# A change to a kernel

A Trainium2 kernel in raw Bass. Each change is traced through the code before it is run; then its result is given, and at the end why.

## The inputs

From the reference program:

~~~python
D_MODEL = 1024
BATCH = 1
SEQ = 256
DEPTH = 1
HEAD_DIM = 64
MIX_WIDTH = D_MODEL
A_WIDTH = D_MODEL // 4
A_HEADS = A_WIDTH // HEAD_DIM
A_DK = HEAD_DIM
A_DV = HEAD_DIM
B_WIDTH = D_MODEL // 2
B_BLOCKS = B_WIDTH // HEAD_DIM
B_CONV = 4
LRU_C = 8.0
C_WIDTH = MIX_WIDTH - A_WIDTH - B_WIDTH
C_HEADS = C_WIDTH // HEAD_DIM
C_DV = HEAD_DIM
C_DK = C_DV // 2
C_GATE_RANK = 16
C_GATE_NORM = 16.0
CHUNK = 64
D_FF = 2688
FFN_CONV = 3
EPS = 1e-6
F_FLOOR = 1e-20
IN_SIZES = (A_HEADS * A_DK, A_HEADS * A_DK, A_HEADS * A_DV, A_HEADS * A_DV,
            B_WIDTH, B_WIDTH,
            C_HEADS * C_DK, C_HEADS * C_DK, C_WIDTH, C_WIDTH, C_GATE_RANK)
IN_SPLITS = tuple(int(s) for s in np.cumsum(IN_SIZES)[:-1])
IN_COLS = int(sum(IN_SIZES))
DEPTH_2 = 2
BLK = 128
GRID_W = 64
WIN_HEADS = 4
WIN_KV_HEADS = 2
WINDOW = 128
MLA_HEADS = 4
MLA_Q_RANK = 256
MLA_KV_RANK = 128
MLA_NOPE = 64
MLA_ROPE = 32
MLA_V = 64
AX_HEADS = 4
AX_KV_HEADS = 2
DIFF_HEADS = 4
DIFF_QK = 32
def setup_inputs(seed=0):
    out = dict(first_inputs(seed))
    for name, value in second_inputs(seed + 1).items():
        if name != "x":
            out[name + "_2"] = value
    return out
def setup_inputs(seed=0):
    import zlib
    import numpy as np
    out = dict(_drawn_inputs(seed))
    spreads = {}
    factors = {'hgrn_norm': 3.765,
     'rg_b_a': 8.0,
     'rg_b_x': 4.866,
     'gla_b_gate': 4.128,
     'gla_norm': 3.719,
     'win_sink_2': 8.0,
     'mla_q_norm_2': 8.0,
     'mla_kv_norm_2': 8.0,
     'ax_q_norm_2': 8.0,
     'ax_k_norm_2': 8.0,
     'diff_subln_2': 8.0}
    for name, (base, spread) in spreads.items():
        noise = np.random.default_rng([zlib.crc32(name.encode()), seed]).standard_normal(out[name].shape)
        drawn = base * np.exp(spread * noise) if base else spread * noise
        out[name] = jnp.asarray(drawn.astype(out[name].dtype))
    for name, factor in factors.items():
        out[name] = (out[name] * factor).astype(out[name].dtype)
    return out
~~~

## The kernel

This version passes the check below. Parts that the changes do not touch are left out, as marked.

~~~python
from contextlib import ExitStack
import numpy as np
import concourse.bass as bass
from concourse import mybir
from concourse.alu_op_type import AluOpType as ALU
F32 = mybir.dt.float32
BF16 = mybir.dt.bfloat16
I32 = mybir.dt.int32
F32R = mybir.dt.float32r
ACT = mybir.ActivationFunctionType
X = mybir.AxisListType.X
P = 128
S = 256
M = S // P
D = 1024
KD = D // P
HALF = 512
# ... lines 18 to 35 left out
WIN_Q, WIN_K, WIN_V = 0, 256, 384
MLA_Q, MLA_KV, MLA_KR = 512, 768, 896
AX_Q, AX_K, AX_V = 928, 1184, 1312
DF_Q, DF_K, DF_V = 1440, 1696, 1952
NOPE, ROPE = 64, 32
DFF2 = 2816
FT2 = DFF2 // P
# ... lines 43 to 53 stand in the diff
FFN_FIRST = [sum(FFN_TILES[:f]) for f in range(len(FFN_TILES))]
TAIL = 4
RING = 4
DOWN_LAG = (2, 1)
T_ORDER = [A_Q, A_F, C_Q, B_X, B_X + 256, B_G, B_G + 256]
TOK_ORDER = [A_I, A_G, C_V, C_G]
CHUNKS = ([("t", 0, j) for j in range(len(T_ORDER))] + [("tok", 0, j) for j in range(len(TOK_ORDER))]
          + [("out", 0, j) for j in range(4)] + [("ffn", 0, j) for j in range(FT1)])
for _l in range(LAYERS):
    CHUNKS += [("ffn", 1 + 2 * _l, j) for j in range(FT2)]
    CHUNKS += [("in2", _l, j) for j in range(len(IN2_CHUNKS))] + [("out2", _l, j) for j in range(4)]
    CHUNKS += [("ffn", 2 + 2 * _l, j) for j in range(FT2)]
CHUNK_NO = {c: i for i, c in enumerate(CHUNKS)}
# ... lines 67 to 69 left out
PAR_AT = {name: sum(n for _, n in PARS[:i]) for i, (name, _) in enumerate(PARS)}
N_PAR = sum(n for _, n in PARS)
GAINS = [("ax_q_norm_2", 64), ("ax_k_norm_2", 64), ("diff_subln_2", 64), ("win_sink_2", 4), ("lam", 128), ("init", 2)]
KINDS = ["win", "ax", "dif", "mla"]
SLOTS = [(kind, m, pr) for kind in KINDS for m in range(M) for pr in range(4 if kind == "dif" else 2)]
UNITS = [(kind, m, pr) for kind in KINDS for m in range(M) for pr in range(2)]
SLOTS_OF = [[v for v in range(len(SLOTS)) if SLOTS[v][:2] == (kind, m) and (SLOTS[v][2] // 2 if kind == "dif" else SLOTS[v][2]) == pr]
# ... lines 77 to 87 left out
OUT_PAIRS = {"out": ((2, 4), (0, 6)), "out2": ((0, 4), (2, 6))}
PROB_RING = 4
# ... lines 90 to 122 left out
        self.sem, self.n, self.at, self.counted = sem, 0, {}, False
    def one(self, event=None, by=1):
        self.n += by
        self.at[event] = self.n
        return by
# ... lines 128 to 134 left out
def program(nc, A, C, out):
    ctx = ExitStack()
    with ctx:
        def sb(name, shape, dt=F32):
            return ctx.enter_context(nc.sbuf_tensor(name, shape, dt))
        bank = [ctx.enter_context(nc.psum_tensor(f"bank{i}", [P, HALF], F32)) for i in range(8)]
# ... lines 141 to 154 left out
        wt_high, wt_low_v, wt_low_p = signal("weights_high"), signal("weights_low_vector"), signal("weights_low_pool")
        dn_high, dn_low = signal("down_high"), signal("down_low")
        t_done, tok_done = signal("feature_product_done"), signal("token_product_done")
# ... lines 158 to 163 left out
        x_added, var_done, dev_done, scale_done = (signal(n) for n in ("x_added", "variance_done", "deviation_done", "scale_done"))
        normed_a, normed_v = signal("normed_scalar"), signal("normed_vector")
        h_turned = signal("h_transposed")
        h_high, h_low = signal("h_high"), signal("h_low")
# ... lines 168 to 195 left out
        st_gu = [sb(f"st_gu{i}", [P, KD * WCOLS]) for i in range(2)]
        hi_gu = [sb(f"hi_gu{i}", [P, KD * WCOLS], F32R) for i in range(2)]
        lo_gu = [sb(f"lo_gu{i}", [P, KD * WCOLS], F32R) for i in range(2)]
        st_dn = [sb(f"st_dn{i}", [P, D]) for i in range(2)]
        x = sb("x", [P, M, D])
        n = sb("n", [P, M, D])
        xT = sb("xT", [P, KD, 2, S], F32R)
        xTh, xTl = xT[:, :, 0, :], xT[:, :, 1, :]
        at_down = -(-nc.sbuf_base // 32) * 32
        hi_out3 = sb("hi_out3", [P, KD * WCOLS], F32R)
        lo_out3 = sb("lo_out3", [P, KD * WCOLS], F32R)
        at_proj = -(-nc.sbuf_base // 32) * 32
        proj = sb("proj", [P, M, IN2])
        def over(name, width, offset):
            return nc.alloc_sbuf_tensor_at(name, [P, width], F32R, offset=offset)
        hi_out2, lo_out2 = over("hi_out2", KD * WCOLS, at_proj), over("lo_out2", KD * WCOLS, at_proj + 4 * KD * WCOLS)
        hi_dn = [over(f"hi_dn{i}", D, (at_down, at_proj)[i // 2] + 4 * D * (i % 2)) for i in range(RING)]
        lo_dn = [over(f"lo_dn{i}", D, (at_down, at_proj)[i // 2] + 4 * (KD * WCOLS + D * (i % 2))) for i in range(RING)]
# ... lines 214 to 219 left out
        zeros = sb("zeros", [P, HALF], BF16)
# ... lines 221 to 224 left out
        gb = sb("gb", [P, 2, D])
# ... lines 226 to 231 left out
        gbo = sb("gbo", [P, M, D])
# ... lines 233 to 256 left out
        def all_partitions(ap1d, width):
            return ap1d.rearrange("(a n) -> a n", a=1).to_broadcast([P, width])
        c = Carve()
        o_tok = n
        ig = proj[:, :, 0:D]
# ... lines 262 to 265 left out
        ks = c(2, 3, S)
        zf = ks[:, 0, 0:2, :]
# ... lines 268 to 272 left out
        sil = n[:, :, HALF:D]
        spl, lb, oml, lbt = c(4), c(2), c(2), c(2)
        lr, wup = c(S), c(P)
        xpv = proj[:, :, D:D + 2 * (S + 4)].rearrange("p m (b s) -> p m b s", b=2)
# ... lines 277 to 280 left out
        wab = [t_[:, :, :].rearrange("p a b -> p (a b)").rearrange("p (b j) -> p b j", b=4) for t_ in (nonlin, act32)]
# ... lines 282 to 306 left out
        gains = c2(sum(width for _, width in GAINS))
        hq = c2(M, 16)
        hr = hq[:, :, 8:16]
        SCALE_A, SCALE_B, SCALE_C, SCALE_D = HD ** -0.5, (NOPE + ROPE) ** -0.5, HD ** -0.5, 32 ** -0.5
        gv, at = {}, 0
        for name, width in GAINS:
            gv[name] = gains[:, at:at + width]
            at += width
        lr_st, lr_hi, lr_lo = (t_[:, 0:KD * LR_RANK] for t_ in (st_dn[0], hi_dn[0], lo_dn[0]))
        wuq3 = st_dn[0][:, 0:768].rearrange("p (k n) -> p k n", k=2)
        wukv2 = st_dn[1][:, 0:HALF]
# ... lines 318 to 321 left out
        v_of = {"win": (proj, PWIN_V), "mla": (n, 768), "ax": (proj, PAX_V), "dif": (proj, PDF_V)}
        om = [gbo[:, m, :] for m in range(M)]
        def slot_smalls(v):
            return [small[:, 4 + PROB_RING * w + v % PROB_RING, 0:2] for w in range(4)]
        def pair_smalls(v):
            at = v % PROB_RING
            return [small[:, 4 + PROB_RING * w + at:4 + PROB_RING * w + at + 2, 0:2] for w in range(4)]
        def prob_bank(u):
            return bank[7 if UNITS[u][0] == "mla" else 3]
# ... lines 331 to 341 stand in the diff
        low_by_pool = {CHUNK_NO["t", 0, 0]} | {CHUNK_NO["out2", l, 1] for l in range(LAYERS)}
        def outside_ring(c):
            kind, _, j = CHUNKS[c]
            return kind in ("out", "out2") and j >= 2 or kind == "in2" and j == 2
        def third_place(c):
            return CHUNKS[c][0] != "in2" and CHUNKS[c][2] == 2
        def high_of(c):
# ... lines 349 to 366 stand in the diff
            if heads is None:
                return [tuple(split_view(t_, c) for t_ in tensors)]
            staged = tensors[0][:, :].rearrange("p (k a b d) -> p b k a d", k=KD, a=heads, b=2)
            kept = [t_[:, :].rearrange("p (k b a d) -> p b k a d", k=KD, a=heads, b=2) for t_ in tensors[1:]]
            return [(staged[:, b], *(t_[:, b] for t_ in kept)) for b in range(2)]
# ... lines 372 to 378 stand in the diff
                return IN2_CHUNKS[j]
            return [({"t": T_ORDER, "tok": TOK_ORDER}[kind][j], width_of(c))]
        def half_source(c, i):
            kind, st, j = CHUNKS[c]
            w = A["w_out"][0] if kind == "out" else A["w_out_2"][st]
            b0 = OUT_PAIRS[kind][j // 2][i]
            return w[b0 * P:(b0 + 2) * P, (j % 2) * HALF:(j % 2 + 1) * HALF].rearrange("(k p) n -> p k n", p=P)
        def pair_source(c, w):
            _, f, j = CHUNKS[c]
# ... lines 388 to 401 left out
        def wait_low(eng, c):
            s = wt_low_p if c in low_by_pool else wt_low_v
            eng.wait_ge(s.sem, s[c])
# ... lines 405 to 415 left out
        def wait_used(eng, c):
            kind, st, j = CHUNKS[c]
            if kind == "ffn":
                eng.wait_ge(up_done.sem, up_done[tile_no(st, j)])
            elif kind == "t" or kind == "in2" and j in FEATURES2:
                eng.wait_ge(t_done.sem, t_done[c, 1 if width_of(c) == WCOLS else 0])
            else:
                eng.wait_ge(tok_done.sem, tok_done[c, 0 if kind == "out2" and j == 0 else 1])
        def hT_quad(t_, m, q):
            return t_[:, 4 * q:4 * q + 4, m * P:(m + 1) * P]
        NORMS = [(1.0, EPS1, False, None), (1.0, EPS1, False, ("out", 0)), (1.0, EPS1, False, ("ffn", 0))]
        for l in range(LAYERS):
            for st in (("ffn", 1 + 2 * l), ("out2", l), ("ffn", 2 + 2 * l)):
# ... lines 429 to 438 left out
        def wait_summed(eng, i, m, h):
# ... lines 440 to 442 left out
            else:
                eng.wait_ge(tok_done.sem, tok_done[CHUNK_NO[kind, st, 2 + h], m])
        def sync_program(sp):
            def load_cols(c):
# ... lines 447 to 449 left out
                if CHUNKS[c][0] in ("out", "out2"):
                    for i in range(2):
                        sp.dma_start(cols_view(st_gu[c % 2], c)[:, 2 * i:2 * i + 2, :], half_source(c, i)).then_inc(ld.sem, ld.dma(c if i else None))
                    return
                for c0, width in pieces_of(c):
                    sp.dma_start(cols_view(st_gu[c % 2], c)[:, :, at:at + width], cols_source(c, c0, width)).then_inc(
                        ld.sem, ld.dma(c if at + width == width_of(c) else None))
                    at += width
# ... lines 458 to 474 left out
            def norm_rows(i):
                sp.wait_ge(normed_v.sem, normed_v[i - 1, 1, 1])
                if i == 2:
                    sp.dma_start(gb[:, 0, :], all_partitions(A["norm_final"], D)).then_inc(norm_rows_loaded.sem, norm_rows_loaded.dma(i))
                else:
                    for w, name in enumerate(("ln_g_2", "ln_b_2")):
                        sp.dma_start(gb[:, w, :], all_partitions(A[name][(i - 3) // 3, (i - 3) % 3], D)).then_inc(
# ... lines 482 to 538 left out
            sp.dma_start(gb[:, 0, :], all_partitions(A["norm_ffn"][0], D)).then_inc(norm_rows_loaded.sem, norm_rows_loaded.dma(1))
            ffn_first_loads(0)
            sp.wait_ge(h_low.sem, h_low[1, 1, 1])
            ffn_loads(0)
            for l in range(LAYERS):
                ffn_first_loads(1 + 2 * l)
                ffn_loads(1 + 2 * l)
                for j in range(len(IN2_CHUNKS)):
# ... lines 547 to 551 left out
                for j in range(2):
                    load_cols(CHUNK_NO["out2", l, j])
                norm_rows(4 + 3 * l)
                for j in range(2, 4):
                    load_cols(CHUNK_NO["out2", l, j])
                ffn_first_loads(2 + 2 * l)
                if l + 1 < LAYERS:
                    sp.wait_ge(h_low.sem, h_low[("mix", l), 1, 1])
                    layer_vectors(l + 1)
                ffn_loads(2 + 2 * l)
            for m in range(M):
                for h in range(2):
                    sp.wait_ge(normed_v.sem, normed_v[LAST, m, h])
                    sp.dma_start(out[0, m * P:(m + 1) * P, h * HALF:(h + 1) * HALF], x[:, m, h * HALF:(h + 1) * HALF]).then_inc(
                        stored.sem, stored.dma((m, h)))
            sp.wait_ge(stored.sem, stored[1, 1])
        def pool_program(pool):
            def weights_low(c):
                pool.wait_ge(wt_high.sem, wt_high[c])
                for staged, high, low in split_views([st_gu[c % 2], high_of(c), low_of(c)], c):
# ... lines 572 to 579 left out
            def k_factors(lev):
# ... lines 581 to 588 left out
                pool.tensor_tensor(ks[:, z], gk, e3, ALU.mult).then_inc(k_decayed.sem, k_decayed.one(lev))
# ... lines 590 to 594 left out
            def axial_gains(l, m):
                axh = proj[:, m, PAX_Q:PAX_Q + 384].rearrange("p (h d) -> p h d", d=HD)
# ... lines 597 to 616 left out
            def axial_rotation(l, m):
                rp = rope[:, m, :].rearrange("p (a b) -> p a b", a=6)
                axh = proj[:, m, PAX_Q:PAX_Q + 384].rearrange("p (h d) -> p h d", d=HD)
# ... lines 620 to 623 left out
            def key_rotation(l, m):
# ... lines 625 to 628 left out
                pool.tensor_copy(mkk[:, m, :, 64:96], bc(proj[:, m, PKR:PKR + 32], 1, 4)).then_inc(own_p.sem, own_p.one())
# ... lines 630 to 647 left out
        def tensor_program(pe):
# ... lines 649 to 659 left out
            def fill(b, count):
                for _ in range(count):
                    pe.matmul(bank[b][:, :], zeros[:, 0:P], zeros[:, :], start=True, stop=True, skip_group_check=True)
            def wait_h(event, m, k):
                if k % 4 == 0:
                    pe.wait_ge(h_low.sem, h_low[event, m, k // 4])
# ... lines 666 to 676 left out
            def t_block(c, z, b, first=False):
                hv, lv = (t_[c % 2][:, :].rearrange("p (k n) -> p k n", k=KD)[:, :, z * P:(z + 1) * P] for t_ in (hi_gu, lo_gu))
                if first:
                    pe.wait_ge(wt_high.sem, wt_high[c])
                    for k in range(KD):
                        if k % 2 == 0:
                            pe.wait_ge(h_high.sem, h_high[0, k // 2])
                        pe.matmul(bank[b][:, 0:S], hv[:, k, :], xTh[:, k, :], start=k == 0, stop=False)
                    for k in range(KD):
                        if k % 2 == 0:
                            pe.wait_ge(h_low.sem, h_low[0, k // 2])
                        pe.matmul(bank[b][:, 0:S], hv[:, k, :], xTl[:, k, :], start=False, stop=False)
                    wait_low(pe, c)
                    for k in range(KD):
                        i = pe.matmul(bank[b][:, 0:S], lv[:, k, :], xTh[:, k, :], start=False, stop=k == KD - 1)
                else:
                    wait_low(pe, c)
                    for k in range(KD):
                        i = mm3(bank[b][:, 0:S], (hv[:, k, :], lv[:, k, :]), (xTh[:, k, :], xTl[:, k, :]), k == 0, k == KD - 1)
                i.then_inc(t_done.sem, t_done.one((c, z)))
            def token_half(c, m, o, event=None):
                hv, lv = cols_view(high_of(c), c), cols_view(low_of(c), c)
                ms_ = slice(m * P, (m + 1) * P)
                wait_low(pe, c)
                for k in range(KD):
                    if event is not None:
                        wait_h(event, m, k)
                    i = mm3(o, (xTh[:, k, ms_], xTl[:, k, ms_]), (hv[:, k, :], lv[:, k, :]), k == 0, k == KD - 1)
                i.then_inc(tok_done.sem, tok_done.one((c, m)))
            def token_chunk(c, out_of):
                for m in range(M):
                    token_half(c, m, out_of(m))
            def gate_up(f, j, event=None):
                g, c = tile_no(f, j), CHUNK_NO["ffn", f, j]
                gate, up = bank[4 + g % 2], bank[6 + g % 2]
                hv, lv = pair_view(high_of(c), c), pair_view(low_of(c), c)
                wait_low(pe, c)
                for w, b, done in ((0, gate, gate_done), (1, up, up_done)):
                    for k in range(KD):
# ... lines 716 to 718 left out
                        pe.matmul(b[:, :], hv[:, w, k, :], xT[:, k, :, :].rearrange("p a b -> p (a b)"), start=k == 0, stop=k == KD - 1,
                                  skip_group_check=True)
                    for k in range(KD):
                        i = pe.matmul(b[:, 0:S], lv[:, w, k, :], xTh[:, k, :], start=False, stop=k == KD - 1, skip_group_check=True)
# ... lines 723 to 729 left out
            def gate_up_tokens(f, j, m, event=None, turned=None):
                g, c = tile_no(f, j), CHUNK_NO["ffn", f, j]
                o = bank[(4, 6)[m] + g % 2][:, 0:S].rearrange("p (w n) -> p w n", w=2)
                hv, lv = pair_view(high_of(c), c), pair_view(low_of(c), c)
                ts = slice(m * P, (m + 1) * P)
                wait_low(pe, c)
                for k in range(KD):
# ... lines 737 to 740 left out
                    i = mm3(o, (xTh[:, k, ts], xTl[:, k, ts]), (hv[:, :, k, :], lv[:, :, k, :]), k == 0, k == KD - 1)
                done = tok_gate_up if m == 0 else up_done
                i.then_inc(done.sem, done.one(g))
            def down(f, j, m):
# ... lines 745 to 749 left out
                for h in range(2):
                    hs, ts = slice(h * HALF, (h + 1) * HALF), slice(m * P, (m + 1) * P)
                    i = mm3(bank[2 * m + h][:, :], (actTh[:, t, ts], actTl[:, t, ts]), (hi_dn[t][:, hs], lo_dn[t][:, hs]),
# ... lines 753 to 757 left out
            def ffn(f, i, src):
                tail = range(FFN_TILES[f] - TAIL, FFN_TILES[f])
                turn(src, i, 0)
                idle = 6 + tile_no(f, 0) % 2
                fill(idle, 4)
                if f == 0:
                    fill(idle, 6)
                    turn(src, i, 1)
                    fill(idle, 5)
                else:
                    gate_up_tokens(f, 0, 0, i)
                    gate_up_tokens(f, 1, 0)
                    fill(idle, 1)
                    turn(src, i, 1)
                    fill(idle, 4)
# ... lines 773 to 790 left out
            fill(2, 5)
# ... lines 792 to 806 left out
            for k in range(KD):
                ks_ = slice(k * LR_RANK, (k + 1) * LR_RANK)
                i = mm3(bank[6][0:LR_RANK, 0:S], (lr_hi[:, ks_], lr_lo[:, ks_]), (xTh[:, k, :], xTl[:, k, :]), k == 0, k == KD - 1)
# ... lines 810 to 814 left out
            def chunk(j):
# ... lines 816 to 824 left out
                else:
# ... lines 826 to 831 left out
                    token_chunk(c, lambda m: bank[6 + m][:, 0:WCOLS])
            def slot_of(b, r, pr):
                return (2 * pr + b, r * P) if b < 2 else (2 + b, pr * P)
            def scores(lev, pr, kt, qt, narrow=(False, True)):
                qq, kk = (gq, gk) if lev == 0 else (qs[:, lev % 2], ks[:, lev % 2])
                for b, r in ((0, 0), (1, 0), (0, 1), (1, 1), (0, 2), (2, 0), (1, 2), (3, 0)):
# ... lines 838 to 840 left out
                    bk, c0 = slot_of(b, r, pr)
                    i = pe.matmul(bank[bk][:, c0:c0 + P], kk[base:base + rws, blk, kt * P:(kt + 1) * P],
# ... lines 843 to 845 left out
            def outputs(m, part, vt):
                if part == 1:
                    pe.matmul(bank[6 + m][:, :], zeros[:, 0:P], zeros[:, :], start=True, stop=False, skip_group_check=True)
                for b in range(4):
                    for r, (head, _, _, _) in enumerate(BANK_HEADS[b]):
                        v0 = (head * HD) if head < 4 else 512 + (head - 4) * HD
                        i = pe.matmul(bank[6 + m][:, head * HD:(head + 1) * HD], scoreT[:, part, BANK_SLOT[b] + r, :], ig[:, vt, v0:v0 + HD],
                                      start=(part == 0), stop=(part != 1), skip_group_check=True)
                i.then_inc(o_done.sem, o_done.one((m, part)))
# ... lines 855 to 865 left out
            for lev in range(LEV_N):
# ... lines 867 to 874 left out
                else:
                    pe.wait_ge(tok_copied_a.sem, tok_copied_a[10, 1])
                    fill(7, 4)
                    pe.wait_ge(selected.sem, selected[lev - 1, 1, 0])
                    scores(lev, 0, 0, 1, (False,))
                    fill(7, 3)
# ... lines 881 to 890 left out
            def out_part(m, h, q):
                cn = CHUNK_NO["out", 0, 2 * q + h]
                hv, lv = cols_view(high_of(cn), cn), cols_view(low_of(cn), cn)
                ts = slice(m * P, (m + 1) * P)
                wait_low(pe, cn)
                for kk, k in enumerate(((2, 3, 4, 5), (0, 1, 6, 7))[q]):
                    i = mm3(bank[2 * m + h][:, :], (xTh[:, k, ts], xTl[:, k, ts]), (hv[:, kk, :], lv[:, kk, :]), q == 0 and kk == 0, q == 1 and kk == 3,
                            skip_group_check=True)
                i.then_inc(tok_done.sem, tok_done.one((cn, m)))
            fill(5, 4)
# ... lines 901 to 910 left out
            out_part(*early[3], 0)
            pe.wait_ge(mix_low.sem, mix_low[3])
            for m in range(M):
                for h in range(2):
                    out_part(m, h, 1)
# ... lines 916 to 931 stand in the diff
                    cn = CHUNK_NO["in2", l, c]
                    if c == 2:
                        pe.wait_ge(h_low.sem, h_low[i, 1, z])
                    else:
                        wait_projected(pe, l, c - 1, z)
                    if c not in FEATURES2:
                        token_half(cn, z, bank[6 + z][:, 0:width_of(cn)])
                        return
                    hv, lv = cols_view(high_of(cn), cn), cols_view(low_of(cn), cn)
                    wait_low(pe, cn)
                    for k in range(KD):
                        p = mm3(bank[6 + z][:, 0:S], (hv[:, k, z * P:(z + 1) * P], lv[:, k, z * P:(z + 1) * P]), (xTh[:, k, :], xTl[:, k, :]), k == 0, k == KD - 1)
                    p.then_inc(t_done.sem, t_done.one((cn, z)))
                def axial_turn(w):
                    if w == 0:
                        pe.wait_ge(h_low.sem, h_low[i, 0, 1])
# ... lines 948 to 950 left out
                    for b in range(2 - w):
                        for m in range(M):
                            src = proj[:, m, PAX_Q + b * P:PAX_Q + (b + 1) * P] if w == 0 else proj[:, m, PAX_K:PAX_K + P]
                            t = pe.transpose(bank[5][:, (2 * b + m) * P:(2 * b + m + 1) * P], src, ident[:, :])
# ... lines 955 to 964 left out
                def up_projection(m, w):
# ... lines 966 to 972 left out
                    ts = slice(m * P, (m + 1) * P)
                    if w == 0:
                        for b in range(2):
                            t = pe.matmul(bank[5][:, 0:384], cT[:, b, ts], wuq3[:, b, :], start=(b == 0), stop=(b == 1))
                    else:
                        t = pe.matmul(bank[5][:, :], cT[:, 2, ts], wukv2, start=True, stop=True)
                    t.then_inc(up_proj.sem, up_proj.one((l, m, w)))
                def latent_turn(w, p0):
# ... lines 981 to 985 left out
                    src = (mq, mkk)[w]
                    for z in range(2):
                        for m in range(M):
                            t = pe.transpose(bank[5][0:96, (2 * z + m) * P:(2 * z + m + 1) * P], src[:, m, p0 + z, :], ident[:, :])
                    t.then_inc(qk_turned.sem, qk_turned.one((l, "mla", w, p0)))
                def logits(v0):
                    for v in (v0, v0 + 1):
                        if BANK_BEFORE[v] is not None:
                            pe.wait_ge(exp_ok.sem, exp_ok[l, BANK_BEFORE[v]])
                        elif LOGIT_BANK[v] == 6:
# ... lines 996 to 1002 stand in the diff
                            wait_projected(pe, l, c, z)
                    if v0 == FIRST_SLOT["dif"]:
                        for c, z in ((6, 0), (6, 1), (7, 0), (7, 1)):
                            wait_projected(pe, l, c, z)
                    if v0 == FIRST_SLOT["ax"]:
# ... lines 1008 to 1010 left out
                    kind, m, _ = SLOTS[v0]
                    ts = slice(m * P, (m + 1) * P)
# ... lines 1013 to 1019 left out
                    for z in range(2):
                        for v in (v0, v0 + 1):
                            pr = SLOTS[v][2]
                            if kind == "mla":
                                q_, k_ = mlaq[0:96, 2 * pr + z, ts], mlak[0:96, 2 * pr + z, :]
                            elif kind == "dif":
                                rows_ = slice(32 * pr, 32 * pr + 32)
                                q_, k_ = difq[rows_, z, ts], difk[rows_, z, :]
                            else:
                                rows_ = slice(64 * pr, 64 * pr + 64)
                                q_, k_ = (winq, axq)[kind == "ax"][rows_, z, ts], (wink, axk)[kind == "ax"][rows_, :]
# ... lines 1031 to 1033 left out
                def probabilities(u):
                    kind, _, _ = UNITS[u]
# ... lines 1036 to 1041 left out
                    elif u == FIRST_UNIT["mla"]:
                        pe.wait_ge(h_low.sem, h_low[("mix", l), 1, 0])
                    else:
                        pe.wait_ge(prob_copied.sem, prob_copied[l, u - 1])
                    for b in range(2 * M):
                        if kind == "dif":
                            src = pb[:, SLOTS_OF[u][b // M] % PROB_RING, (b % M) * P:(b % M + 1) * P]
                        else:
                            src = pb[:, SLOTS_OF[u][0] % PROB_RING, b * P:(b + 1) * P]
                        t = pe.transpose(prob_bank(u)[:, b * P:(b + 1) * P], src, ident[:, :])
                    t.then_inc(prob_turned.sem, prob_turned.one((l, u)))
                def weighted(u):
                    kind, m, pr = UNITS[u]
                    pe.wait_ge(prob_copied.sem, prob_copied[l, u])
                    if u == 0:
                        pe.wait_ge(h_low.sem, h_low[i, 0, 0])
# ... lines 1058 to 1072 left out
                def turn_mix(m, q):
                    if q == 0:
# ... lines 1075 to 1077 left out
                        else:
                            pe.wait_ge(h_low.sem, h_low[("mix", l), 0, 0])
# ... lines 1080 to 1086 left out
                def out_part(m, h, q, blocks=range(KD // 2)):
                    cn = CHUNK_NO["out2", l, 2 * q + h]
                    hv, lv = cols_view(high_of(cn), cn), cols_view(low_of(cn), cn)
                    ts = slice(m * P, (m + 1) * P)
                    wait_low(pe, cn)
                    pe.wait_ge(h_low.sem, h_low[("mix", l), m, q])
                    for kk in blocks:
                        k = 4 * q + kk
                        p = mm3(bank[2 * m + h][:, :], (xTh[:, k, ts], xTl[:, k, ts]), (hv[:, kk, :], lv[:, kk, :]), k == 0, k == KD - 1, skip_group_check=True)
                    if blocks[-1] == KD // 2 - 1:
                        p.then_inc(tok_done.sem, tok_done.one((cn, m)))
# ... lines 1098 to 1147 left out
        def scalar_program(act):
            def weights_high(c):
# ... lines 1150 to 1153 left out
                for staged, high in split_views([st_gu[c % 2], high_of(c)], c):
                    i = act.activation(high, staged, ACT.Copy)
                i.then_inc(wt_high.sem, wt_high.one(c))
# ... lines 1157 to 1161 left out
            def turned_high(event, m, quads=(0, 1)):
                for q in quads:
                    act.wait_ge(h_turned.sem, h_turned[event, m, q])
                    act.activation(hT_quad(xTh, m, q), turn_bank(event, m, q)[:, :].rearrange("p (a b) -> p a b", a=4), ACT.Copy).then_inc(
                        h_high.sem, h_high.one((event, m, q)))
            def first_norm():
                for m in range(M):
# ... lines 1169 to 1172 left out
                    for q in ((0, 1) if m == 0 else (1,)):
                        qs_ = slice(q * HALF, (q + 1) * HALF)
# ... lines 1175 to 1180 left out
                for j in range(KD // 2):
                    act.wait_ge(h_turned.sem, h_turned[0, j])
                    for z in range(2):
                        i = act.activation(xTh[:, 2 * j + z, :], bank[4 + j][:, z * S:(z + 1) * S], ACT.Copy, scale=col("norm_mix", 2 * j + z))
                    i.then_inc(h_high.sem, h_high.one((0, j)))
            def deviation(i, m):
                for h in range(2):
                    act.wait_ge(x_added.sem, x_added[i, m, h])
                    junk, xs = (act32, nonlin)[h][:, :, :].rearrange("p a b -> p (a b)"), x[:, m, h * HALF:(h + 1) * HALF]
# ... lines 1190 to 1196 left out
                act.activation(sd[:, m:m + 1], ms[:, m:m + 1], ACT.Sqrt, scale=1.0 / D).then_inc(dev_done.sem, dev_done.one((i, m)))
# ... lines 1198 to 1221 left out
            def first_downs(f):
                if f % 2 == 0:
                    last = CHUNK_NO["out" if f == 0 else "out2", 0 if f == 0 else (f - 2) // 2, 3]
                    act.wait_ge(tok_done.sem, tok_done[last, 1])
                for j in range(2):
                    down_weights_high(tile_no(f, j))
            def ffn(f):
# ... lines 1229 to 1250 left out
                for j in range(by_tokens, tiles):
# ... lines 1252 to 1265 left out
                    follows = CHUNK_NO["ffn", f, j] + 2 < len(CHUNKS)
# ... lines 1267 to 1322 left out
            def half_chunk(j, z):
# ... lines 1324 to 1329 left out
                else:
                    act.wait_ge(tok_done.sem, tok_done[c, z])
                    act.activation(ig[:, z, (j - 4) * 256:(j - 3) * 256], bank[6 + z][:, 0:WCOLS], ACT.Copy).then_inc(
# ... lines 1333 to 1337 left out
            def lru_gates(g):
                dst, bias = ((ra, "rg_b_a"), (gi, "rg_b_x"))[g]
                for pair in range(2):
                    act.wait_ge(lru_gated.sem, lru_gated[g, pair])
                    for b in (2 * pair, 2 * pair + 1):
                        i = act.activation(dst[:, b, :], bank[6 + pair][:, (b % 2) * S:(b % 2 + 1) * S], ACT.Sigmoid, bias=col(bias, b))
                    i.then_inc(lru_gate_ok.sem, lru_gate_ok.one((g, pair)))
            def head_squares(m, part, sq):
                act.wait_ge(o_done.sem, o_done[m, part])
# ... lines 1347 to 1349 left out
                act.activation(sq[:, 0:HALF], bank[6 + m][:, :], ACT.Square).then_inc(heads_squared.sem, heads_squared.one(m))
# ... lines 1351 to 1398 left out
            act.wait_ge(tok_done.sem, tok_done[10, 1])
            act.activation(xTh[:, 2:6, :], gi, ACT.Copy).then_inc(lru_high.sem, lru_high.one(0))
# ... lines 1401 to 1407 left out
            for j, dst in enumerate((0, 1, 6, 7)):
                act.wait_ge(heads_turned.sem, heads_turned[j])
                act.activation(xTh[:, dst, :], bank[4 + j][:, 0:S], ACT.Copy, scale=head_gain(j)).then_inc(heads_high.sem, heads_high.one(j))
            weights_high(CHUNK_NO["out", 0, 3])
            act.preload_act_table(ACT.Sqrt)
            norm_behind_out(1, 0)
            first_downs(0)
            ffn(0)
# ... lines 1416 to 1422 stand in the diff
                        dst, src = copied_views(b, l, c, z)
                        p = act.activation(dst, src, ACT.Copy)
                    elif c == 5 or c == 3:
                        at = z if c == 5 else 2
                        act.activation(cT[:, at, :], b[:, 0:S], ACT.Copy, scale=lat_gain[:, at:at + 1])
                        p = act.activation(sqT[:, at, :], b[:, 0:S], ACT.Square)
                    else:
                        dst, scale = {2: (winq, SCALE_A), 6: (difq, SCALE_D), 7: (difk, 1.0)}[c]
                        p = act.activation(dst[:, z, :], b[:, 0:S], ACT.Copy, scale=scale)
                    p.then_inc(proj_a.sem, proj_a.one((l, c, z)))
                def exponentials(v):
                    kind, m, pr = SLOTS[v]
                    nm, sm, _, ex = slot_smalls(v)
# ... lines 1436 to 1442 left out
                        for z in range(2):
                            p = act.activation(ex[:, z:z + 1], nm[:, z:z + 1], ACT.Exp, bias=gv["win_sink_2"][:, 2 * pr + z:2 * pr + z + 1])
                    p.then_inc(exp_ok.sem, exp_ok.one((l, v)))
                def probabilities(u):
                    act.wait_ge(prob_turned.sem, prob_turned[l, u])
# ... lines 1448 to 1454 stand in the diff
                act.activation(hr[:, :, 2:8], hr[:, :, 2:8], ACT.Sqrt).then_inc(axial_dev.sem, axial_dev.one(l))
                weights_high(CHUNK_NO["in2", l, 4])
                project(2, 1)
                act.wait_ge(lam_sum.sem, lam_sum[l])
                act.activation(lexp, lsum, ACT.Exp).then_inc(lam_exp.sem, lam_exp.one(l))
                project(3, 1)
                weights_high(CHUNK_NO["in2", l, 5])
                exponentials(0)
                project(4, 1)
                weights_high(CHUNK_NO["in2", l, 6])
                split_after = {1: ("in2", l, 7), 3: ("in2", l, 8), 5: ("out2", l, 0), 7: ("out2", l, 1), 12: ("out2", l, 2), 13: ("out2", l, 3)}
                units = len(UNITS)
                for s in range(units):
# ... lines 1468 to 1472 left out
                    if s < len(BESIDE) and by_scalar(*BESIDE[s]):
                        project(*BESIDE[s])
# ... lines 1475 to 1505 left out
        def vector_program(dve):
            def weights_low(c):
                if c in low_by_pool:
                    return
                dve.wait_ge(wt_high.sem, wt_high[c])
                for staged, high, low in split_views([st_gu[c % 2], high_of(c), low_of(c)], c):
# ... lines 1512 to 1519 left out
            def turned_low(event, m, quads=(0, 1)):
                for q in quads:
                    dve.wait_ge(h_high.sem, h_high[event, m, q])
                    dve.tensor_tensor(hT_quad(xTl, m, q), turn_bank(event, m, q)[:, :].rearrange("p (a b) -> p a b", a=4),
                                      hT_quad(xTh, m, q).bitcast(F32), ALU.subtract).then_inc(h_low.sem, h_low.one((event, m, q)))
            def add(i, m, h):
                xs = x[:, m, h * HALF:(h + 1) * HALF]
                wait_summed(dve, i, m, h)
                dve.scalar_tensor_tensor(out=xs, in0=xs, scalar=NORMS[i][0], in1=bank[2 * m + h][:, :], op0=ALU.mult, op1=ALU.add,
                                         accum_out=row_sum[:, m, h:h + 1]).then_inc(x_added.sem, x_added.one((i, m, h)))
            def centre(i, m):
                dve.wait_ge(x_added.sem, x_added[i, m, 1])
                if NORMS[i][2]:
                    dve.tensor_scalar(minus_mean[:, m:m + 1], row_sum[:, m, 0:1], row_sum[:, m, 1:2], -1.0 / D, ALU.add, ALU.mult).then_inc(
                        mean_done.sem, mean_done.one((i, m)))
            def statistics(i, m, h):
                dve.bn_stats(stats[:, m, h, :], x[:, m, h * HALF:(h + 1) * HALF]).then_inc(own_v.sem, own_v.one())
            def variance(i, m):
                one = slice(m, m + 1)
# ... lines 1539 to 1545 left out
                else:
                    dve.wait_ge(squares_summed.sem, squares_summed[i, m])
                    k = dve.tensor_scalar(ms[:, one], square_sum[:, m, 0:1], square_sum[:, m, 1:2], NORMS[i][1] * D, ALU.add, ALU.add)
                k.then_inc(var_done.sem, var_done.one((i, m)))
            def normalize(i, m):
                one = slice(m, m + 1)
                halves = [(h, slice(h * HALF, (h + 1) * HALF)) for h in range(2)]
# ... lines 1553 to 1605 left out
            def first_norm():
                def scales(m):
                    one = slice(m, m + 1)
# ... lines 1609 to 1621 left out
                dve.tensor_scalar(n[:, 1, 0:HALF], x[:, 1, 0:HALF], rs[:, 1:2], None, ALU.mult).then_inc(normed_v.sem, normed_v.one((0, 1, 0)))
                for j in range(KD // 2):
                    dve.wait_ge(h_high.sem, h_high[0, j])
                    for z in range(2):
                        zs = slice(z * S, (z + 1) * S)
                        i = dve.scalar_tensor_tensor(out=xTl[:, 2 * j + z, :], in0=bank[4 + j][:, zs], scalar=col("norm_mix", 2 * j + z), in1=xTh[:, 2 * j + z, :].bitcast(F32),
                                                     op0=ALU.mult, op1=ALU.subtract)
                    i.then_inc(h_low.sem, h_low.one((0, j)))
# ... lines 1630 to 1632 left out
            def ffn(f):
                tiles = FFN_TILES[f]
                by_tokens = BY_TOKENS if f else 0
                def product_tokens(j, m):
                    g, ts = tile_no(f, j), slice(m * P, (m + 1) * P)
                    dve.wait_ge(nonlin_done.sem, nonlin_done[g, m])
                    dve.scalar_tensor_tensor(out=act32[:, g % 2, ts], in0=nonlin[:, g % 2, ts], scalar=0.5, in1=bank[(4, 6)[m] + g % 2][:, P:2 * P],
# ... lines 1640 to 1657 left out
                for j in range(by_tokens, tiles):
# ... lines 1659 to 1678 left out
                    follows = CHUNK_NO["ffn", f, j] + 2 < len(CHUNKS)
# ... lines 1680 to 1747 left out
            def factors(lev, src, dst, done):
# ... lines 1749 to 1751 left out
                dve.tensor_tensor(dst[:, lev % 2], src, e3, ALU.mult).then_inc(done.sem, done.one(lev))
# ... lines 1753 to 1778 left out
            def head_sums(m, sq):
                dve.wait_ge(heads_squared.sem, heads_squared[m])
                dve.tensor_reduce(hsum[:, m, :], sq[:, 0:HALF].rearrange("p (h d) -> p h d", d=HD), X, ALU.add).then_inc(own_v.sem, own_v.one())
            def gated(m):
                dve.wait_ge(gate_silu.sem, gate_silu[m])
                dve.wait_ge(heads_squared.sem, heads_squared[m])
                dve.tensor_tensor(o_tok[:, m, 0:HALF], bank[6 + m][:, :], sil[:, m, :], ALU.mult).then_inc(own_v.sem, own_v.one())
            decays(1)
            for lev in range(LEV_N - 1):
# ... lines 1788 to 1792 left out
                if lev == 0:
                    factors(1, gq, qs, q_decayed)
                    factors(1, gk, ks, k_decayed)
# ... lines 1796 to 1823 left out
            dve.tensor_tensor(xTl[:, 2:6, :], gi, xTh[:, 2:6, :].bitcast(F32), ALU.subtract).then_inc(mix_low.sem, mix_low.one("lru"))
# ... lines 1825 to 1834 left out
            for m in range(M):
                o3 = o_tok[:, m, 0:HALF].rearrange("p (h d) -> p h d", d=HD)
                dve.tensor_tensor(o3, o3, bc(hrs[:, m, :], 2, HD), ALU.mult).then_inc(heads_ok.sem, heads_ok.one(m))
            weights_low(CHUNK_NO["out", 0, 2])
            for j, dst in enumerate((0, 1, 6, 7)):
                dve.wait_ge(heads_high.sem, heads_high[j])
                dve.scalar_tensor_tensor(out=xTl[:, dst, :], in0=bank[4 + j][:, 0:S], scalar=head_gain(j), in1=xTh[:, dst, :].bitcast(F32),
                                         op0=ALU.mult, op1=ALU.subtract).then_inc(mix_low.sem, mix_low.one(j))
            weights_low(CHUNK_NO["out", 0, 3])
            norm_behind_out(1, 0)
            first_downs(0)
            ffn(0)
# ... lines 1847 to 1853 stand in the diff
                        p = dve.tensor_copy(*copied_views(b, l, c, z))
                    elif c == 3:
                        p = dve.tensor_copy(wink, b[:, 0:S])
                    else:
                        dst, scale = {2: (winq, SCALE_A), 6: (difq, SCALE_D), 7: (difk, 1.0)}[c]
                        p = dve.tensor_scalar(dst[:, z, :], b[:, 0:S], scale, None, ALU.mult)
                    p.then_inc(proj_v.sem, proj_v.one((l, c, z)))
                def axial_squares(m):
                    axh = proj[:, m, PAX_Q:PAX_Q + 384]
# ... lines 1863 to 1888 left out
                def reciprocals(u):
# ... lines 1890 to 1894 left out
                    if kind == "dif":
                        _, sm, rr, ratio = pair_smalls(first)
# ... lines 1897 to 1907 left out
                    _, sm, rr, ex = slot_smalls(first)
# ... lines 1909 to 1921 left out
                def turned_copy(event, dst, width, scale):
                    dve.wait_ge(qk_turned.sem, qk_turned[event])
                    p, b = dst.shape[0], bank[5][0:dst.shape[0], 0:width]
                    if len(dst.shape) == 3:
                        b = b.rearrange("p (a b) -> p a b", a=2)
                    dve.tensor_scalar(dst, b, scale, None, ALU.mult).then_inc(qk_copied.sem, qk_copied.one(event))
# ... lines 1928 to 1938 left out
                def subln():
# ... lines 1940 to 1942 left out
                    dve.tensor_scalar(hq[:, :, 0:4], hq[:, :, 0:4], gv["init"][:, 1:2], None, ALU.mult).then_inc(own_v.sem, own_v.one())
                    own()
                    for m in range(M):
                        d3 = om[m][:, 768:1024].rearrange("p (h d) -> p h d", d=HD)
                        dve.tensor_tensor(d3, d3, bc(hq[:, m, 0:4], 2, HD), ALU.mult).then_inc(own_v.sem, own_v.one())
                        own()
# ... lines 1949 to 1960 stand in the diff
                weights_low(CHUNK_NO["in2", l, 3])
                dve.wait_ge(axial_dev.sem, axial_dev[l])
                dve.reciprocal(hr[:, :, 2:8], hr[:, :, 2:8]).then_inc(axial_ok.sem, axial_ok.one(l))
                project(2, 0)
                weights_low(CHUNK_NO["in2", l, 4])
                lambda_and_sink()
                project(3, 0)
                maxima(0)
                weights_low(CHUNK_NO["in2", l, 5])
                project(4, 0)
                maxima(1)
                reciprocals(0)
                split_after = {0: ("in2", l, 6), 2: ("in2", l, 7), 4: ("in2", l, 8), 6: ("out2", l, 0), 12: ("out2", l, 2), 13: ("out2", l, 3)}
                units = len(UNITS)
                for s in range(units + 1):
# ... lines 1976 to 1988 left out
                    if s < len(BESIDE) and not by_scalar(*BESIDE[s]):
                        project(*BESIDE[s])
# ... lines 1991 to 2039 left out
def kernel(**inputs):
# ... lines 2041 to 2052 left out
    out = nc.dram_tensor("out", (1, S, D), F32, kind="ExternalOutput").ap()
# ... lines 2054 to 2056 left out
~~~

## The check

Each version is built for the chip and then run in the instruction-level simulator with its race detector on. The run must end, and the outputs must be finite and agree with the reference within bounds. A version can fail by a data race, a semaphore race, a deadlock, NaN or inf, wrong values, a read of memory that it has not written, or a refusal by the build. The simulator fills memory that was never written with NaN and refuses most reads of bytes that still belong to an earlier tile. The race detector takes semaphore waits and drains, with what follows from them, as order. Queue order serves between TensorE's matmuls and transposes, except in the row-tile case below; on another engine it does not order a compute instruction's write after an earlier compute instruction's read, whatever the distance. It also counts as data races, when nothing orders them, two engines on one PSUM bank and 32-partition quadrant, reads included; two matmuls from different row tiles of one tiling mode into one bank and quadrant; and two Pool instructions in which different Q7 cores both read or both write the same 16 partitions, the cores being counted from each operand's start partition. A wait on an engine's compute instruction covers its earlier compute instructions. Most reads of SBUF or PSUM bytes last written under another tensor's name are refused, padding included.

## Change 1, to the kernel above

~~~diff
--- before.py
+++ after.py
@@ -43,11 +43,13 @@
 EPS2 = 1e-5
 ALPHA = float((2 * LAYERS) ** 0.25)
 WCOLS = 256
-IN2_CHUNKS = [[(AX_Q, 256)], [(AX_K, 128), (MLA_KR, 32)], [(WIN_Q, 256)], [(WIN_K, 128), (MLA_KV, 128)],
+IN2_BY_HALF = [(MLA_KR, 96), (AX_Q + 128, 64), (AX_Q + 64, 64), (AX_Q + 192, 192)]
+IN2_CHUNKS = [IN2_BY_HALF, IN2_BY_HALF, [(WIN_Q, 256)], [(WIN_K, 128), (MLA_KV, 128)],
               [(WIN_V, 128), (AX_V, 128)], [(MLA_Q, 256)], [(DF_Q, 256)], [(DF_K, 256)], [(DF_V, 256)]]
 FEATURES2 = (2, 3, 5, 6, 7)
-TOKENS2 = {4: 0, 0: 256, 1: 512, 8: 672}
-PWIN_V, PAX_V, PAX_Q, PAX_K, PKR, PDF_V = 0, 128, 256, 512, 640, 672
+HALF_ROWS2 = (0, 1)
+TOKENS2 = {4: 0, 1: 256, 8: 672}
+PWIN_V, PAX_V, PKR, PAX_Q, PAX_K, PDF_V = 0, 128, 256, 288, 544, 672
 BESIDE = [(c, z) for c in range(5, len(IN2_CHUNKS)) for z in range(2)]
 FFN_TILES = [FT1] + [FT2] * (2 * LAYERS)
 BY_TOKENS = 2
@@ -331,11 +333,8 @@
         def by_scalar(c, z):
             return z == 1 or c == 5
         def copied_views(b, l, c, m):
-            dst, src = proj[:, m, TOKENS2[c]:TOKENS2[c] + width_of(CHUNK_NO["in2", l, c])], b[:, 0:width_of(CHUNK_NO["in2", l, c])]
-            if c == 0:
-                dst = dst.rearrange("p (b a d) -> p b a d", b=2, a=2)
-                src = src.rearrange("p (a b d) -> p b a d", a=2, b=2)
-            return dst, src
+            width = width_of(CHUNK_NO["in2", l, c])
+            return proj[:, m, TOKENS2[c]:TOKENS2[c] + width], b[:, 0:width]
         def wait_projected(eng, l, c, z):
             s = proj_a if by_scalar(c, z) else proj_v
             eng.wait_ge(s.sem, s[l, c, z])
@@ -349,18 +348,21 @@
             return (hi_out2 if third_place(c) else hi_out3) if outside_ring(c) else hi_gu[c % 2]
         def low_of(c):
             return (lo_out2 if third_place(c) else lo_out3) if outside_ring(c) else lo_gu[c % 2]
+        def by_half_rows(c):
+            kind, _, j = CHUNKS[c]
+            return kind in ("out", "out2") or kind == "in2" and j in HALF_ROWS2
         def width_of(c):
             kind, st, j = CHUNKS[c]
             if kind == "in2":
                 return sum(width for _, width in IN2_CHUNKS[j])
             return HALF if kind in ("out", "out2") else WCOLS
         def cols_view(t_, c):
-            k = KD // 2 if CHUNKS[c][0] in ("out", "out2") else KD
+            k = KD // 2 if by_half_rows(c) else KD
             return t_[:, :].rearrange("p (k n) -> p k n", k=k)[:, :, 0:width_of(c)]
         def pair_view(t_, c):
             return t_[:, :].rearrange("p (w k n) -> p w k n", w=2, k=KD)
         def split_view(t_, c):
-            return t_[:, :] if width_of(c) >= WCOLS else cols_view(t_, c)
+            return t_[:, :] if width_of(c) in (WCOLS, HALF) else cols_view(t_, c)
         def split_views(tensors, c):
             kind, _, j = CHUNKS[c]
             heads = {2: 2, 6: 4, 7: 4}.get(j) if kind == "in2" else None
@@ -372,7 +374,8 @@
         def cols_source(c, c0, width):
             kind, st, j = CHUNKS[c]
             w = {"t": A["w_in"][0], "tok": A["w_in"][0], "in2": A["w_in_2"][st]}[kind]
-            return w[:, c0:c0 + width].rearrange("(k p) n -> p k n", p=P)
+            rows_ = slice(j * (KD // 2) * P, (j + 1) * (KD // 2) * P) if by_half_rows(c) else slice(0, D)
+            return w[rows_, c0:c0 + width].rearrange("(k p) n -> p k n", p=P)
         def pieces_of(c):
             kind, st, j = CHUNKS[c]
             if kind == "in2":
@@ -916,16 +919,31 @@
             ffn(0, 1, n)
             def first_projections(l):
                 i = 3 + 3 * l
-                c = CHUNK_NO["in2", l, 0]
+                def part(j, m):
+                    c = CHUNK_NO["in2", l, j]
+                    hv, lv = cols_view(high_of(c), c), cols_view(low_of(c), c)
+                    o, ts = bank[m][:, 0:width_of(c)], slice(m * P, (m + 1) * P)
+                    ks = range(j * KD // 2, (j + 1) * KD // 2)
+                    pe.wait_ge(wt_high.sem, wt_high[c])
+                    pe.wait_ge(h_high.sem, h_high[i, m, j])
+                    for k in ks:
+                        pe.matmul(o, xTh[:, k, ts], hv[:, k - ks[0], :], start=k == 0, stop=False)
+                    pe.wait_ge(h_low.sem, h_low[i, m, j])
+                    for k in ks:
+                        pe.matmul(o, xTl[:, k, ts], hv[:, k - ks[0], :], start=False, stop=False)
+                    wait_low(pe, c)
+                    for k in ks:
+                        p = pe.matmul(o, xTh[:, k, ts], lv[:, k - ks[0], :], start=False, stop=k == KD - 1)
+                    p.then_inc(tok_done.sem, tok_done.one((c, m)))
                 turn(x, i, 0)
-                fill(7, 4)
-                token_half(c, 0, bank[0][:, 0:WCOLS], i)
-                fill(7, 3)
+                fill(7, 1)
+                for j in HALF_ROWS2:
+                    part(j, 0)
+                fill(7, 1)
                 turn(x, i, 1)
-                pe.wait_ge(x_added.sem, x_added[i, 1, 0])
-                token_half(c + 1, 0, bank[2][:, 0:width_of(c + 1)])
-                token_half(c, 1, bank[1][:, 0:WCOLS], i)
-                token_half(c + 1, 1, bank[3][:, 0:width_of(c + 1)])
+                fill(5, 1)
+                for j in HALF_ROWS2:
+                    part(j, 1)
             def mixers(l):
                 i = 3 + 3 * l
                 def half(c, z):
@@ -996,7 +1014,7 @@
                             wait_projected(pe, l, 8, 0)
                         else:
                             wait_projected(pe, l, 1, 0)
-                            wait_projected(pe, l, 0, 1)
+                            wait_projected(pe, l, 1, 1)
                     if v0 == FIRST_SLOT["win"]:
                         pe.wait_ge(slopes_ok.sem, slopes_ok["all"])
                         for c, z in ((2, 0), (2, 1), (3, 0)):
@@ -1416,7 +1434,7 @@
             norm(2)
             def mixers(l):
                 def project(c, z):
-                    cn, b = CHUNK_NO["in2", l, c], (bank[(0, 2)[c] + z] if c < 2 else bank[6 + z])
+                    cn, b = CHUNK_NO["in2", l, c], (bank[z] if c == 1 else bank[6 + z])
                     done = t_done if c in FEATURES2 else tok_done
                     act.wait_ge(done.sem, done[cn, z])
                     if c not in FEATURES2:
@@ -1448,7 +1466,6 @@
                     if u >= 2:
                         act.wait_ge(weighed.sem, weighed[l, u - 2])
                     act.activation(ptb[:, u % 2, :], prob_bank(u)[:, :], ACT.Copy).then_inc(prob_copied.sem, prob_copied.one((l, u)))
-                project(0, 1)
                 project(1, 1)
                 weights_high(CHUNK_NO["in2", l, 3])
                 act.wait_ge(axial_var.sem, axial_var[l])
@@ -1847,7 +1864,7 @@
             norm(2)
             def mixers(l):
                 def project(c, z):
-                    cn, b = CHUNK_NO["in2", l, c], (bank[(0, 2)[c] + z] if c < 2 else bank[6 + z])
+                    cn, b = CHUNK_NO["in2", l, c], (bank[z] if c == 1 else bank[6 + z])
                     done = t_done if c in FEATURES2 else tok_done
                     dve.wait_ge(done.sem, done[cn, z])
                     if c not in FEATURES2:
@@ -1949,12 +1966,9 @@
                         p = dve.tensor_tensor(d3, d3, bc(gv["diff_subln_2"], 1, 4), ALU.mult)
                     p.then_inc(sub_ok.sem, sub_ok.one(l))
                 weights_low(CHUNK_NO["in2", l, 2])
-                project(0, 0)
                 project(1, 0)
-                wait_projected(dve, l, 0, 0)
                 wait_projected(dve, l, 1, 0)
                 axial_squares(0)
-                wait_projected(dve, l, 0, 1)
                 wait_projected(dve, l, 1, 1)
                 axial_squares(1)
                 dve.tensor_scalar(hr[:, :, 2:8], hq[:, :, 2:8], 1.0 / HD, EPS2, ALU.mult, ALU.add).then_inc(axial_var.sem, axial_var.one(l))
~~~

### Trace

1. Hunks in order.
 - Constants: `IN2_CHUNKS[0]` and `[1]` both become `IN2_BY_HALF`. `TOKENS2` loses chunk 0 and puts chunk 1 at 256. `PKR, PAX_Q, PAX_K` become 256, 288, 544.
 - `copied_views` becomes a plain copy with no head permutation.
 - `by_half_rows` is new. `cols_view` and `split_view` change shape for in2 chunks 0 and 1.
 - `cols_source` takes a row range.
 - `first_projections`: `part(j, m)` accumulates into `bank[m]`, with new waits on `wt_high` and `h_high`. Fills go to banks 7 and 5, and the `x_added` wait goes.
 - `logits` waits on (1,1) where it waited on (0,1).
 - Scalar and Vector `project`: bank `z` for chunk 1, and the calls for chunk 0 go.

2. Are the columns right? The pieces start at `MLA_KR` = 896 with 96 columns: KR 896..927, then AX_Q 928..991, head 0. `AX_Q + 128` is head 2 and `AX_Q + 64` is head 1. `AX_Q + 192` with 192 columns is head 3 (1120..1183) and AX_K (1184..1311). The width is 96+64+64+192 = 416. In `proj` this gives KR 256:288, query heads 0, 2, 1, 3 at 288:544 and K at 544:672. The removed rearrange sent source head 2a+b to destination 2b+a, which is order 0, 2, 1, 3. The layouts agree, `PAX_Q:PAX_Q + 384` is 288:672, and `PDF_V` starts at 672 with no overlap.

3. Are the shapes and bytes covered? The tile has `KD * WCOLS` = 2048 floats. With k=4 a row block is 512, cut to 0:416. The DMA pieces write at 0, 96, 160 and 224, the last ending at 416 = `width_of(c)`, so only that one records the event. The source has `rows_` 0:512 for j=0 and 512:1024 for j=1, giving four k blocks each. `split_view` uses `cols_view` because 416 is neither 256 nor 512, so exactly the loaded elements are read and split. Columns 416:512 are never loaded, and no printed reader takes them. Widths 128+32 under the old test and 256 or 512 under the new one leave the other chunks as they were. The initial `at` of `load_cols` is in left-out lines.

4. The accumulation in `part`. For m=0, j=0: k=0 has `start=True`, and k=0..3 run the three products with `stop` False. For j=1, `range(4, 8)` with `hv[:, k - 4]`: `start` is False and the last low product at k=7 has `stop=True`. Only one group is open in `bank[0]`. The output is 416 fp32, 1664 bytes, inside one 2 KiB bank. For m=1 the same happens in `bank[1]`. The Trainium skill's PSUM page makes `first_mm` clear the whole bank on the quadrants written, and no second group shares these banks. All three split products occur for every k, so the sum is the same as `mm3`. The local `ks` hides only the outer tensor inside `part`.

5. Operand visibility. `hv` is read after `wt_high[c]`, `xTh` after `h_high[i, m, j]` (quad j covers k=4j..4j+3), `xTl` after `h_low[i, m, j]`, and `lv` after `wait_low`. Each read has its producer's wait, and the names are unchanged.

6. Question: does writing `bank[0]` after `h_high`, earlier than the old wait on `h_low`, collide with Vector still reading the transposed quad in `turned_low`? `turn_bank` is left out, but other waits show the placement. `half` waits `h_low[i, 1, z]` before bank 6+z for chunk 2. `axial_turn` waits `h_low[i, 0, 1]` before bank 5. `weighted` waits `h_low[i, 0, 0]` at u=0. So the quads stand in banks 4, 5, 6 and 7, and `bank[0]` is none of them.

7. Does `bank[0]` or `bank[1]` still have a reader in `add(i, 0, h)`? Both adds feed the row statistics that the normalisation of m=0 needs. Its result is transposed by `turn(x, i, 0)`, and `h_high[i, 0, 0]` follows that. So both reads finish before the first matmul. Banks 2 and 3 are no longer written here, so the removed wait on `x_added[i, 1, 0]` guarded a write that is gone; later use comes after the m=1 normalisation has been consumed by `turn(x, i, 1)` and `part(j, 1)`.

8. The fills. `fill(7, 1)` twice precedes `turn(x, i, 1)`, which is where bank 7 becomes live. `fill(5, 1)` follows `turn(x, i, 1)`; bank 5 held quad (0,1), and `part(1, 0)` has already waited `h_low[i, 0, 1]`. Vector waited for Scalar's `h_high` first, so both readers are finished. Had bank 7 been filled there, quad (1,1) would have been lost; bank 5 is clear of it.

9. Semaphores. `tok_done` is raised in order (c0,0), (c1,0), (c0,1), (c1,1): relative values 1, 2, 3, 4. `project(1, 0)` waits for 2 and reads bank 0 while Tensor may write bank 1. `project(1, 1)` waits for 4 and reads bank 1. `wait_used` on c0 looks up [c0,1] = 3 and on c1 looks up 4; both exist. The increments all come from Tensor, so the count has one order.

10. Could a cycle arise because chunk 1's split is now needed before `turn(x, i, 1)`, where the old order needed it after? The feed-forward loops use `CHUNK_NO["ffn", f, j] + 2`: the last tile of `ffn(1 + 2l)` is followed by in2 chunk 1, so the split belongs to that loop rather than to `mixers`, which begins with chunk 2 on Vector. The placement inside the loop's tail is left out. In `ffn(1)`, `gate_up_tokens(f, 1, 0)` likewise needs the second chunk before `turn(src, i, 1)`. No printed line puts the split behind m=1.

11. Projection waits. `by_scalar(1, 1)` is true and `by_scalar(1, 0)` is false, so the events (1,0) on Vector and (1,1) on Scalar exist. `logits` waits for both before reusing the drained banks 0 and 1. Vector waits (1,0) before `axial_squares(0)` and (1,1) before `axial_squares(1)`. Key rotation reads `PKR`, formerly also in chunk 1; its wait is left out. A left-out lookup of event (l, 0, z) would fail at build, but no printed line has one.

12. Operands stay legal: F32R matmuls with 416 moving columns, PSUM copies on Scalar and Vector, nothing of PSUM on Pool.

13. Weighing: no fault is established. The riskiest new access is the write to `bank[0]` after `h_high` only, closed by the placement of the quads in banks 4 to 7, with `fill(5, 1)` next, closed by `pe.wait_ge(h_low.sem, h_low[i, m, j])` in `part(1, 0)`. The remaining doubt is the left-out tail that orders chunk 1's split. The forecast is a pass.

Verdict before the run: it passes the check (chance of passing: 84 in 100).

### Result

The version passed the check. It also gave the right result on a Trainium2 chip.

## Why change 1 passed

A near version failed with a data race:

~~~text
PsumBankConflict: PSUM bank conflict (core 0): Activation READ(bank7) and the earlier PE WRITE(bank7) both use PSUM bank 7, partitions 0-31, and nothing orders them: the earlier instruction is PE instruction #2888 and engine Activation is only synchronized with PE instructions through #2887.
Prior Instruction I-3215 :  PE Matmult out=[dt.float32@bank7_set:[[512, 128], [1, 512]]] in=[dt.bfloat16@zeros_set:[[512, 128], [1, 512]], dt.bfloat16@zeros_set:[[512, 128], [1, 128]]] start_tensor_calc=True stop_tensor_calc=True tile_size=(128, 128) tile_position=(0, 0) 
[cut]
~~~

From that version to this one:

~~~diff
--- before.py
+++ after.py
@@ -942,5 +942,5 @@
                 fill(7, 1)
                 turn(x, i, 1)
-                fill(7, 1)
+                fill(5, 1)
                 for j in HALF_ROWS2:
                     part(j, 1)
~~~

The easiest place to break was the warm-up fill that this change adds between `turn(x, i, 1)` and `part(j, 1)`. `fill` writes a whole PSUM bank with `start=True`. `turn(x, i, 1)` has just put its quads in PSUM banks for `turned_high` on Scalar and `turned_low` on Vector, and `turn_bank`, which names those banks, is left out. The printed waits place quad (1,1) likely in bank 7.

The near version had `fill(7, 1)` there. Its message names a PE write to bank 7 from `zeros`, instruction #2888, against an Activation read of bank 7 synchronized only through #2887. The likely reading is that the `h_turned` wait covers the transposes, and the fill comes right after them. The deciding rule, stated by the message and the check, is that two engines on one bank and quadrant need an order, reads included.

This version writes `fill(5, 1)`. By the printed waits, bank 5 likely held quad (0,1). `part(1, 0)` has already executed `pe.wait_ge(h_low.sem, h_low[i, m, j])` with m=0, j=1. Vector raises that event after its own read, which itself waits for Scalar's `h_high`. Both readers are therefore finished before the fill. The two `fill(7, 1)` calls that remain precede `turn(x, i, 1)`.

The trace in hindsight. The forecast was right. Step 8 decided it: it singled out the fill after `turn(x, i, 1)` and closed it with the `h_low[i, 0, 1]` wait. One claim there goes too far: "Had bank 7 been filled there, quad (1,1) would have been lost". The near run shows an unordered read and write on bank 7; whether the quad is lost depends on timing, and that run's message shows no value. Steps 6 and 8 inferred the quads' banks from waits, because `turn_bank` is left out; the near message supports bank 7. Steps 3, 10 and 11 left open the initial `at`, the place of chunk 1's split and the key-rotation wait. The pass settles all three for the simulator, and the chip run also gave the right result.

To carry over. When a change adds or moves a dummy matmul beside PE transposes, check which PSUM bank still awaits its Scalar and Vector readers, and that a wait already executed on the PE queue covers the last reader of the bank being filled.
